# Sample attention: cached keys and cached values loaded, counted and awaited separately, with the first key transposes ahead of the query-block wait

A Trainium2 kernel in raw Bass, reviewed for correctness before it was run.

## The reference

~~~python
import math
import jax, jax.numpy as jnp
from jax import lax
import numpy as np
D_MODEL = 1024
BATCH = 1
SEQ = 512
DEPTH = 2
DEC_BATCH = 8
DEC_SEQ = 16
PAST_LEN = 256
CHUNK = 64
HEAD_DIM = 64
N_MLSTM_HEADS = 4
N_ATT_HEADS = 8
N_POOL_GROUPS = 4
POOL_GROUP_DIM = 64
POOL_WINDOWS = (2, 4, 8, 16)
POOL_HIST = 15
D_MLSTM = N_MLSTM_HEADS * HEAD_DIM
D_ATT = N_ATT_HEADS * HEAD_DIM
D_POOL = N_POOL_GROUPS * POOL_GROUP_DIM
D_MIX = D_MLSTM + D_ATT + D_POOL
N_IDX_HEADS = 4
D_IDX = 64
TOPK_MAX = 256
IDX_QBLK = 32
N_BUCKETS = 32
MAX_DISTANCE = 128
D_FF = 2816
N_EXPERTS = 8
TOP_K = 2
D_FF_EXPERT = 1408
N_DENSE = (DEPTH + 1) // 2
N_MOE = DEPTH // 2
D_IN = 4 * D_MLSTM + 2 * N_MLSTM_HEADS + 3 * D_ATT + N_IDX_HEADS * D_IDX + D_IDX + N_IDX_HEADS + D_POOL
FORGET_BIAS = 3.0
EPS = 1e-6
kernel_name = 'hybrid_streaming_mlstm_dsa_pool_step'
def _split_points():
    sizes = (D_MLSTM, D_MLSTM, D_MLSTM, D_MLSTM, N_MLSTM_HEADS, N_MLSTM_HEADS,
             D_ATT, D_ATT, D_ATT, N_IDX_HEADS * D_IDX, D_IDX, N_IDX_HEADS, D_POOL)
    return [int(s) for s in np.cumsum(sizes)[:-1]]
def _rmsnorm(x, g):
    xf = x.astype(jnp.float32)
    y = xf * lax.rsqrt(jnp.mean(xf * xf, axis=-1, keepdims=True) + EPS)
    return (y * g.astype(jnp.float32)).astype(x.dtype)
def _rel_bucket(rel):
    nb = N_BUCKETS // 2
    max_exact = nb // 2
    ret = jnp.where(rel > 0, nb, 0)
    n = jnp.abs(rel)
    nf = jnp.maximum(n, 1).astype(jnp.float32)
    large = max_exact + (jnp.log(nf / max_exact) / math.log(MAX_DISTANCE / max_exact)
                         * (nb - max_exact)).astype(jnp.int32)
    large = jnp.minimum(large, nb - 1)
    return ret + jnp.where(n < max_exact, n, large)
def _mlstm_chunk(carry, inp):
    c_mat, n_vec, m_sc = carry
    q, k, v, ig, lf = inp
    L = q.shape[2]
    b = jnp.cumsum(lf, axis=-1)
    causal = jnp.tril(jnp.ones((L, L), dtype=bool))
    d_log = jnp.where(causal, b[..., :, None] - b[..., None, :] + ig[..., None, :], -jnp.inf)
    g_log = b + m_sc[..., None]
    m_tok = jnp.maximum(g_log, jnp.max(d_log, axis=-1))
    w_intra = jnp.exp(d_log - m_tok[..., None]) * jnp.einsum('bhjd,bhsd->bhjs', q, k)
    inter = jnp.exp(g_log - m_tok)
    num = (inter[..., None] * jnp.einsum('bhvk,bhjk->bhjv', c_mat, q)
           + jnp.einsum('bhjs,bhsv->bhjv', w_intra, v))
    den = inter * jnp.einsum('bhk,bhjk->bhj', n_vec, q) + jnp.sum(w_intra, axis=-1)
    h = num / jnp.maximum(jnp.abs(den), jnp.exp(-m_tok))[..., None]
    m_new = m_tok[..., -1]
    w_state = jnp.exp(b[..., -1:] - b + ig - m_new[..., None])
    decay = jnp.exp(b[..., -1] + m_sc - m_new)
    c_new = decay[..., None, None] * c_mat + jnp.einsum('bhs,bhsv,bhsk->bhvk', w_state, v, k)
    n_new = decay[..., None] * n_vec + jnp.einsum('bhs,bhsk->bhk', w_state, k)
    return (c_new, n_new, m_new), h
def _dsa_block(q, q_idx, w_idx, q_pos, k, v, k_idx, k_pos, rel_bias, n_sel):
    f32 = jnp.float32
    dots = jnp.einsum('bqjd,bsd->bqjs', q_idx, k_idx).astype(f32) * D_IDX ** -0.5
    score = jnp.einsum('bqj,bqjs->bqs', w_idx.astype(f32), jax.nn.relu(dots))
    admissible = (k_pos[None, :] // CHUNK) <= (q_pos[:, None] // CHUNK)
    score = jnp.where(admissible[None], score, -jnp.inf)
    _, sel = lax.top_k(score, n_sel)
    sel_pos = k_pos[sel]
    ok = (sel_pos // CHUNK) <= (q_pos[None, :, None] // CHUNK)
    gather = jax.vmap(lambda kb, ib: kb[ib])
    k_sel = gather(k, sel)
    v_sel = gather(v, sel)
    logits = jnp.einsum('bqhd,bqkhd->bhqk', q, k_sel).astype(f32) * HEAD_DIM ** -0.5
    bias = rel_bias[_rel_bucket(sel_pos - q_pos[None, :, None])]
    logits = logits + jnp.moveaxis(bias, -1, 1).astype(f32)
    logits = jnp.where(ok[:, None], logits, -jnp.inf)
    probs = jax.nn.softmax(logits, axis=-1).astype(v.dtype)
    return jnp.einsum('bhqk,bqkhd->bqhd', probs, v_sel)
def _pool_mix(u, hist, w_pool_l, scale_l):
    f32 = jnp.float32
    B, T, _ = u.shape
    if hist is None:
        prefix = jnp.zeros((B, POOL_HIST, D_POOL), u.dtype)
        n_hist = 0
    else:
        prefix = hist.astype(u.dtype)
        n_hist = POOL_HIST
    u_ext = jnp.concatenate([prefix, u], axis=1)
    cs = jnp.cumsum(u_ext.astype(f32), axis=1)
    cs = jnp.concatenate([jnp.zeros((B, 1, D_POOL), f32), cs], axis=1)
    t = jnp.arange(T)
    groups = []
    for g, w in enumerate(POOL_WINDOWS):
        sl = slice(g * POOL_GROUP_DIM, (g + 1) * POOL_GROUP_DIM)
        win_sum = cs[:, POOL_HIST + 1:, sl] - cs[:, POOL_HIST + 1 - w:POOL_HIST + 1 - w + T, sl]
        count = jnp.minimum(t + 1 + n_hist, w).astype(f32)
        groups.append(win_sum / count[None, :, None] - u[..., sl].astype(f32))
    pooled = jnp.stack(groups, axis=2)
    mixed = jnp.einsum('btgc,gcd->btgd', pooled, w_pool_l.astype(f32)).reshape(B, T, D_POOL)
    mixed = mixed * scale_l.astype(f32)
    return mixed.astype(u.dtype), u_ext[:, -POOL_HIST:]
def _token_mixers(h, l, hist, p):
    f32 = jnp.float32
    B, T, _ = h.shape
    z = h @ p['w_in'][l]
    mq, mk, mv, mo, mi, mf, aq, ak, av, iq, ik, iw, pu = jnp.split(z, _split_points(), axis=-1)
    def heads(t):
        return t.reshape(B, T, N_MLSTM_HEADS, HEAD_DIM).transpose(0, 2, 1, 3).astype(f32)
    q_m = heads(mq)
    k_m = heads(mk) * HEAD_DIM ** -0.5
    v_m = heads(mv)
    b_g = p['b_gates'][l].astype(f32)
    ig = (mi.astype(f32) + b_g[:N_MLSTM_HEADS]).transpose(0, 2, 1)
    lf = jax.nn.log_sigmoid(mf.astype(f32) + b_g[N_MLSTM_HEADS:]).transpose(0, 2, 1)
    if hist is None:
        nc = T // CHUNK
        def chunks(t):
            return jnp.moveaxis(t.reshape(t.shape[:2] + (nc, CHUNK) + t.shape[3:]), 2, 0)
        init = (jnp.zeros((B, N_MLSTM_HEADS, HEAD_DIM, HEAD_DIM), f32),
                jnp.zeros((B, N_MLSTM_HEADS, HEAD_DIM), f32),
                jnp.zeros((B, N_MLSTM_HEADS), f32))
        (c_new, n_new, m_new), hs = lax.scan(
            _mlstm_chunk, init, (chunks(q_m), chunks(k_m), chunks(v_m), chunks(ig), chunks(lf)))
        hs = jnp.moveaxis(hs, 0, 2).reshape(B, N_MLSTM_HEADS, T, HEAD_DIM)
    else:
        init = (hist[3].astype(f32), hist[4].astype(f32), hist[5].astype(f32))
        (c_new, n_new, m_new), hs = _mlstm_chunk(init, (q_m, k_m, v_m, ig, lf))
    h_mlstm = jax.nn.sigmoid(mo.astype(f32)) * hs.transpose(0, 2, 1, 3).reshape(B, T, D_MLSTM)
    q_a = aq.reshape(B, T, N_ATT_HEADS, HEAD_DIM)
    k_a = ak.reshape(B, T, N_ATT_HEADS, HEAD_DIM)
    v_a = av.reshape(B, T, N_ATT_HEADS, HEAD_DIM)
    q_i = iq.reshape(B, T, N_IDX_HEADS, D_IDX)
    if hist is None:
        n_sel = min(TOPK_MAX, T // 4)
        pos = jnp.arange(T)
        nb = T // IDX_QBLK
        def blocks(t):
            return jnp.moveaxis(t.reshape((B, nb, IDX_QBLK) + t.shape[2:]), 1, 0)
        def one_block(args):
            qb, qib, wb, pb = args
            return _dsa_block(qb, qib, wb, pb, k_a, v_a, ik, pos, p['rel_bias'], n_sel)
        att = lax.map(one_block, (blocks(q_a), blocks(q_i), blocks(iw), pos.reshape(nb, IDX_QBLK)))
        att = jnp.moveaxis(att, 0, 1).reshape(B, T, D_ATT)
    else:
        past = hist[0].shape[1]
        k_all = jnp.concatenate([hist[0].astype(k_a.dtype), k_a], axis=1)
        v_all = jnp.concatenate([hist[1].astype(v_a.dtype), v_a], axis=1)
        kidx_all = jnp.concatenate([hist[2].astype(ik.dtype), ik], axis=1)
        n_sel = min(TOPK_MAX, (past + T) // 4)
        att = _dsa_block(q_a, q_i, iw, past + jnp.arange(T), k_all, v_all, kidx_all,
                         jnp.arange(past + T), p['rel_bias'], n_sel).reshape(B, T, D_ATT)
    h_pool, pool_new = _pool_mix(pu, None if hist is None else hist[6],
                                 p['w_pool'][l], p['pool_scale'][l])
    mix = jnp.concatenate([h_mlstm.astype(h.dtype), att.astype(h.dtype), h_pool], axis=-1)
    out = mix @ p['w_out'][l]
    return out, (k_a, v_a, ik, c_new, n_new, m_new, pool_new)
def _swiglu(x, wa, wb, wc):
    return (jax.nn.silu(x @ wa) * (x @ wb)) @ wc
def _moe(h, w_router, b_router, we1, we3, we2):
    f32 = jnp.float32
    B, T, D = h.shape
    x = h.reshape(B * T, D)
    logits = (x @ w_router).astype(f32) + b_router.astype(f32)
    top_v, top_i = lax.top_k(logits, TOP_K)
    gates = jax.nn.softmax(top_v, axis=-1)
    comb = jnp.sum(jax.nn.one_hot(top_i, N_EXPERTS, dtype=f32) * gates[..., None], axis=1)
    y = jnp.zeros(x.shape, f32)
    for e in range(N_EXPERTS):
        y = y + comb[:, e:e + 1] * _swiglu(x, we1[e], we3[e], we2[e]).astype(f32)
    return y.astype(h.dtype).reshape(B, T, D)
def _layer(x, c, l, hist, p):
    B = x.shape[0]
    mod = (jax.nn.silu(c) @ p['w_ada'][l] + p['b_ada'][l]).reshape(B, 6, D_MODEL)
    sh1, sc1, g1, sh2, sc2, g2 = [mod[:, i, None, :] for i in range(6)]
    h = _rmsnorm(x, p['norm_g'][l, 0]) * (1 + sc1) + sh1
    mix, st = _token_mixers(h, l, hist, p)
    x = x + g1 * mix
    h = _rmsnorm(x, p['norm_g'][l, 1]) * (1 + sc2) + sh2
    j = l // 2
    if l % 2 == 0:
        ffn = _swiglu(h, p['w1'][j], p['w3'][j], p['w2'][j])
    else:
        ffn = _moe(h, p['w_router'][j], p['b_router'][j], p['we1'][j], p['we3'][j], p['we2'][j])
    x = x + g2 * ffn
    return x, st
def _trunk(x, c, hists, p):
    states = []
    for l in range(DEPTH):
        hist = None if hists is None else tuple(s[l] for s in hists)
        x, st = _layer(x, c, l, hist, p)
        states.append(st)
    y = _rmsnorm(x, p['final_g'])
    stacked = [jnp.stack([st[i] for st in states], axis=0) for i in range(7)]
    return y, stacked
def setup_inputs(seed: int = 0) -> dict:
    key = jax.random.key(seed)
    keys = list(jax.random.split(key, 40))
    counter = [0]
    def nrm(shape, scale=1.0):
        k = keys[counter[0]]
        counter[0] += 1
        return jax.random.normal(k, shape, jnp.float32) * scale
    D = D_MODEL
    inputs = {
        'x_prompt': nrm((BATCH, SEQ, D)),
        'x_sample': nrm((DEC_BATCH, DEC_SEQ, D)),
        'c_prompt': nrm((BATCH, D)),
        'c_sample': nrm((DEC_BATCH, D)),
        'cache_k': nrm((DEPTH, DEC_BATCH, PAST_LEN, N_ATT_HEADS, HEAD_DIM)),
        'cache_v': nrm((DEPTH, DEC_BATCH, PAST_LEN, N_ATT_HEADS, HEAD_DIM)),
        'cache_kidx': nrm((DEPTH, DEC_BATCH, PAST_LEN, D_IDX)),
        'state_C': nrm((DEPTH, DEC_BATCH, N_MLSTM_HEADS, HEAD_DIM, HEAD_DIM), 0.5),
        'state_n': nrm((DEPTH, DEC_BATCH, N_MLSTM_HEADS, HEAD_DIM)),
        'state_m': nrm((DEPTH, DEC_BATCH, N_MLSTM_HEADS)),
        'state_pool': nrm((DEPTH, DEC_BATCH, POOL_HIST, D_POOL)),
        'rel_bias': nrm((N_BUCKETS, N_ATT_HEADS), 0.5),
        'norm_g': 1.0 + nrm((DEPTH, 2, D), 0.02),
        'w_ada': nrm((DEPTH, D, 6 * D), 0.5 * D ** -0.5),
        'b_ada': nrm((DEPTH, 6 * D), 0.02),
        'w_in': nrm((DEPTH, D, D_IN), D ** -0.5),
        'b_gates': jnp.concatenate([nrm((DEPTH, N_MLSTM_HEADS), 0.1),
                                    FORGET_BIAS + nrm((DEPTH, N_MLSTM_HEADS), 0.1)], axis=-1),
        'w_pool': nrm((DEPTH, N_POOL_GROUPS, POOL_GROUP_DIM, POOL_GROUP_DIM), POOL_GROUP_DIM ** -0.5),
        'pool_scale': 1.0 + nrm((DEPTH, D_POOL), 0.02),
        'w_out': nrm((DEPTH, D_MIX, D), D_MIX ** -0.5),
        'w1': nrm((N_DENSE, D, D_FF), D ** -0.5),
        'w3': nrm((N_DENSE, D, D_FF), D ** -0.5),
        'w2': nrm((N_DENSE, D_FF, D), D_FF ** -0.5),
        'w_router': nrm((N_MOE, D, N_EXPERTS), D ** -0.5),
        'b_router': nrm((N_MOE, N_EXPERTS), 0.01),
        'we1': nrm((N_MOE, N_EXPERTS, D, D_FF_EXPERT), D ** -0.5),
        'we3': nrm((N_MOE, N_EXPERTS, D, D_FF_EXPERT), D ** -0.5),
        'we2': nrm((N_MOE, N_EXPERTS, D_FF_EXPERT, D), D_FF_EXPERT ** -0.5),
        'final_g': 1.0 + nrm((D,), 0.02),
    }
    return inputs
def reference(x_prompt, x_sample, c_prompt, c_sample, cache_k, cache_v, cache_kidx,
              state_C, state_n, state_m, state_pool, rel_bias, norm_g, w_ada, b_ada,
              w_in, b_gates, w_pool, pool_scale, w_out, w1, w3, w2, w_router, b_router,
              we1, we3, we2, final_g):
    p = {'rel_bias': rel_bias, 'norm_g': norm_g, 'w_ada': w_ada, 'b_ada': b_ada,
         'w_in': w_in, 'b_gates': b_gates, 'w_pool': w_pool, 'pool_scale': pool_scale,
         'w_out': w_out, 'w1': w1, 'w3': w3, 'w2': w2, 'w_router': w_router,
         'b_router': b_router, 'we1': we1, 'we3': we3, 'we2': we2, 'final_g': final_g}
    y_prompt, sp = _trunk(x_prompt, c_prompt, None, p)
    hists = (cache_k, cache_v, cache_kidx, state_C, state_n, state_m, state_pool)
    y_sample, ss = _trunk(x_sample, c_sample, hists, p)
    return (y_prompt, y_sample,
            sp[0], sp[1], sp[2], sp[3], sp[4], sp[5], sp[6],
            ss[0], ss[1], ss[2], ss[3], ss[4], ss[5], ss[6])
_drawn_inputs = setup_inputs
def setup_inputs(seed=0):
    import zlib
    import numpy as np
    out = dict(_drawn_inputs(seed))
    spreads = {}
    factors = {'pool_scale': 4.941, 'b_router': 5.067, 'final_g': 2.933}
    for name, (base, spread) in spreads.items():
        noise = np.random.default_rng([zlib.crc32(name.encode()), seed]).standard_normal(out[name].shape)
        drawn = base * np.exp(spread * noise) if base else spread * noise
        out[name] = __import__('jax').numpy.asarray(drawn.astype(out[name].dtype))
    for name, factor in factors.items():
        out[name] = (out[name] * factor).astype(out[name].dtype)
    return out
~~~

## The kernel before

This version passed the check below.

Parts that the change does not touch are left out, as marked.

~~~python
import math
from contextlib import ExitStack
import numpy as np
import concourse.bass as bass
from concourse import mybir
P = 128
D = 1024
KD = D // P
TP = 512
NB, TS = 8, 16
T = TP + NB * TS
NT = T // P
NTP = TP // P
DEPTH = 2
PAST = 256
NH, HD = 8, 64
NPAIR = NH // 2
MH = 4
IH = 4
HIST = 15
KEYS_S = PAST + TS
SEL_P = min(256, TP // 4)
SEL_S = min(256, KEYS_S // 4)
FE = 1408
NF = FE // P
NE = 8
RIDERS = 32
PASS = P + RIDERS
LEAST_RIDDEN = LEAST_PLAIN = 3
LEAST_PASSES = NE
MOST_RIDDEN = (2 * T - NE) // PASS + NE
MOST_PASSES = MOST_RIDDEN + LEAST_RIDDEN
MAX_PASSES = MOST_PASSES + 1
HALF = T // 2
EPS = 1e-6
NEG = -1e30
INADM = -2e38
MARK = -3e38
SCALE = HD ** -0.5
NBUK = 32
NREL = 640
PADS = TP + NB * (TS + 1)
C_MQ, C_MK, C_MV, C_MO, C_MI = 0, 256, 512, 768, 1024
C_AQ, C_AK, C_AV, C_IQ, C_IK, C_IW, C_PU = 1032, 1544, 2056, 2568, 2824, 2888, 2892
NSLOT = 4
SLOT = 2816
REGION = 16384
SCRATCH = 4684
KEY_COLS = 100
AT_F, AT_I = 64, 96
Z_CHUNKS = ["ik", "iq", "mv", "mo", "av0", "av1", "mq", "mk", "aq0", "aq1", "ak0", "ak1", "pu"]
OUT_CHUNKS = 4
ADA_FIRST = 8
ADA_LATER = [{"index": 5, "prompt_att": 11, "sample_att": 8}, {"index": 3, "prompt_att": 5, "sample_att": 8}]
ADA_MIX = [sum(x.values()) for x in ADA_LATER]
assert ADA_FIRST + sum(ADA_MIX) == 24 * DEPTH
INDEX_UNITS = {("mo", 1): (1, (0, 1)), ("mo", 3): (1, (2, 3)), ("mq", 0): (2, (0, 1)), ("mq", 1): (2, (2, 3)),
               ("aq1", 0): (3, (0, 1)), ("aq1", 1): (3, (2, 3))}
INDEX_ROUNDS = {("av0", 0): (1, 0, 3), ("av0", 2): (1, 3, 6), ("av0", 4): (1, 6, 9),
# ... lines 60 to 63 left out
UP_CHUNKS = [(0, (0,)), (0, (1,))] + [(f, (0, 1)) for f in range(1, NF)]
W2_CHUNKS = [2, 2, 2, 2]
EXPERT_CHUNKS = len(UP_CHUNKS) + len(W2_CHUNKS)
NPLACE = 9
AHEAD = 4
UP_ROWS, DOWN_ROWS = 2 * KD, NF
PASS_ROWS = UP_ROWS + DOWN_ROWS
assert PASS_ROWS % NPLACE == 0
UP_ORDER = [(k, which) for which in range(2) for k in range(KD)]
PARTS = [(0, 512), (512, 1024), (1024, FE)]
RIDER_COLS = 3 * P
RIDER_AT = (0, RIDER_COLS, 2 * RIDER_COLS, FE - RIDER_COLS)
PART_ORDER = (2, 0, 1)
LOOK = 5
RIDER_BLOCK = [(f // 3, f % 3) for f in range(9)] + [(3, f - 8) for f in range(9, NF)]
TRIPS_AT, RIDDEN_TRIPS_AT = 31, 30
CHUNK_DMAS = [len(w) for _, w in UP_CHUNKS] + [1] * len(W2_CHUNKS)
CHUNK_FLOATS = [KD * len(w) * P for _, w in UP_CHUNKS] + [NF * b * P for b in W2_CHUNKS]
assert EXPERT_CHUNKS % NSLOT == 0 and sum(W2_CHUNKS) == KD
STAGES = ["ada"]
# ... lines 84 to 86 left out
SQUARES_BEFORE = {"ada": 0, "out0": 9, "dense": 18, "out1": 34}
ADDED_BEFORE = {"ada": 0, "out0": 6, "dense": 12, "out1": 24}
RESIDUALS_BEFORE = {"out0": 0, "dense": 8, "out1": 24}
FIRST_LOADS, CONST_LOADS = 7, 14
TOK_OUTS = 5 + NB
# ... lines 92 to 163 left out
def build(nc, a, c, o, d):
# ... lines 165 to 169 left out
    ACT = mybir.ActivationFunctionType
    ALU = mybir.AluOpType
    AX = mybir.AxisListType.X
    ctx = ExitStack()
    with ctx:
        def sb(name, shape):
            return ctx.enter_context(nc.sbuf_tensor(name, shape, F32))
        def sem(name):
            return ctx.enter_context(nc.semaphore(name))
# ... lines 179 to 183 left out
        XT = sb("residual_t", [P, KD, T])
        MOD = sb("modulation_t", [P, DEPTH, 6 * KD, 1 + NB])
        VEC = sb("vectors_t", [P, 2 * P])
# ... lines 187 to 191 left out
        spread = ctx.enter_context(nc.sbuf_tensor("spread", [P, NB, P], BF16))
        ident_masks = ctx.enter_context(nc.sbuf_tensor("ident_masks", [P, P], BF16))
# ... lines 194 to 197 left out
        SEL = sb("selected_p", [P, 1280])
        SELS = sb("selected_s", [P, KEYS_S])
        BS = sb("bias_s", [P, KEYS_S])
        SLOT1, SLOT2 = (ctx.enter_context(nc.sbuf_tensor(x, [P, NT], I32)) for x in ("slot1", "slot2"))
        TABLE = ctx.enter_context(nc.sbuf_tensor("token_table", [P, 2, MAX_PASSES], I32))
        PASSES = ctx.enter_context(nc.sbuf_tensor("passes", [1, 32], I32))
        IDX = ctx.enter_context(nc.sbuf_tensor("pass_tokens", [P, 2], I32))
        NOTE = ctx.enter_context(nc.sbuf_tensor("wait_carriers", [P, 2], F32))
        CT9 = sb("conditions_t", [P, KD, 32])
        SUM4 = sb("group_sums", [P, 1 + NB])
        hidden_memory = nc.sbuf_tensor("hidden_t", [P, KD, T], F32)
        HT = hidden_memory.__enter__()
        scratch_memory = nc.sbuf_tensor("scratch", [P, SCRATCH], F32)
        TMP = scratch_memory.__enter__()
        mix_memory = nc.sbuf_tensor("mix_t", [P, KD, T], F32)
        MIX = mix_memory.__enter__()
        ring_memory = nc.sbuf_tensor("weight_ring", [P, NSLOT, SLOT], F32)
        WR = ring_memory.__enter__()
        region_memory = nc.sbuf_tensor("region", [P, REGION], F32)
        REG = region_memory.__enter__()
        FILL_X = ident[:, 0:HD].bitcast(BF16)
        FILL_Y = spread[:, 0:4, :].rearrange("p b t -> p (b t)")
        MASK_P, MASK_S = SEL[:, 0:640].bitcast(BF16), SELS[:, 0:KEYS_S // 2].bitcast(BF16)
        V_ADA, V_NORM, V_FIN, V_POOL = 0, DEPTH * 6 * KD, P, P + KD
# ... lines 222 to 238 left out
        AQ, AK = r(NPAIR, T), r(NPAIR, T)
        mlstm_at = NPAIR * T * 2
        MQ, MK = r(2, T), r(2, T)
        MQ_MK = REG[:, mlstm_at:mlstm_at + 4 * T]
        IQ, IK = r(2, T), r(T)
        AV = r(NT, NH * HD)
        MVA = r(NT, MH, HD + 1)
        MO = r(NT, MH * HD)
        mva_at = mlstm_at + 7 * T + NT * NH * HD
        MVA_MO = REG[:, mva_at:mva_at + NT * MH * (2 * HD + 1)]
        PUP, PUS = r(2, HIST + TP), r(2, NB, HIST + TS)
        IWT = r(NT, IH)
        r = carver(REG)
        _, DENSE_PRODUCT, _, SG = r(NF, HALF), r(NF, HALF), r(2, SLOT), r(2, HALF)
        r = carver(REG)
        _, _, _, PRODUCT, SGM = r(FE), r(6, FE), r(2 * NF, P), r(FE), r(FE)
        SGM_RIDERS, PRODUCT_RIDERS = r(RIDER_COLS), r(RIDER_COLS)
        h = carver(HTf)
        GR, YB = h(D), h(D)
        HRB = carver(MIX[:, :, :].rearrange("p k t -> p (k t)"))(NT, D)
        r = carver(MIX[:, :, :].rearrange("p k t -> p (k t)"))
        _, XR, ACTR, GR_RIDERS, YB_RIDERS = r(2 * KD, P), r(KD, RIDERS), r(3, P), r(D), r(D // 4)
        GATE_ROWS, GATES_SPREAD = h(2, D), h(KD, P)
        FINAL_ROW = SEL[:, 0:D]
        r = carver(REG)
        YA, YC = r(NT, D), r(NT, D)
        GATE_DIAGONALS = r(2, NT, P)
        r = carver(REG)
        XIN, CIN, ROWS = r(NT, D), r(D, parts=1 + NB), r(2, P)
        BROW, BUK, RBT = r(NH, NREL), r(NREL), r(NH)
        SPREAD_IN = r(NB, P)
# ... lines 270 to 272 left out
        CH, DC, DCX = g(2, 12, parts=MH), g(12, parts=MH), g(MH, 12, parts=MH)
        RW = carver(REG)(3, T, parts=MH)
        tail = [carver(WR[:, s, KD * 256:]) for s in range(NSLOT)]
        AR, ML, MT = (tail[s](PADS, parts=MH) for s in range(3))
        TOK, DEC = tail[0](NT, 4, MH), tail[1](MH, 12)
        RLP = carver(PUP[:, :, :].rearrange("p k t -> p (k t)"))(2, TP)
        SC, TOP8 = TMP[:, 2 * KD * 256:2 * KD * 256 + TP], TMP[:, 2 * KD * 256 + TP:2 * KD * 256 + TP + 8]
        g = carver(TMP)
        MQM, CPR, CTP = g(2, NB, P), g(MH, HD, parts=HD + 1), g(2, HD + 1)
        NMX, DM = g(MH, P, parts=MH), [g(MH, P), tail[3](MH, P)]
        NUM, T1 = g(MH, HD + 1), g(MH, HD + 1)
        REC, HTM, KW = g(MH), g(MH * HD), g(MH, HD)
        m = carver(MIXf)
        CS = m(NB, MH, HD, parts=HD + 1)
        CTS, KWM = m(NB, 2, HD + 1), m(NB, HD)
        h = carver(HTf)
        KIC, KIT, ADA_ROWS = h(NB * 2, 2, HD), h(NB, KEYS_S), h(2, 256)
        KWM = [KWM, ADA_ROWS.rearrange("p h n -> p (h n)").rearrange("p (b k) -> p b k", k=HD)]
        SAMPLE_BANKS = (7, 0, 1, 2)
        g = carver(TMP)
        QM, _, RL = MQM, g(2 * NB * P + 512), g(2, TP)
        g = carver(TMP)
        BH, PT = g(4, TP), g(2, 2, 4, P)
        NMR, SUMR, PROMPT_ROWS = g(2, 2), g(2, 2), g(2, 256)
        LG = [WR[:, 0:2, KD * 256:KD * 256 + TP], WR[:, 2:4, KD * 256:KD * 256 + TP],
              HTf[:, 4 * D:4 * D + 2 * TP].rearrange("p (h t) -> p h t", h=2)]
        h = carver(HTf)
        KVS = [h(2, 2, NH * HD), h(2, 2, NH * HD)]
        QB = h(NB, NPAIR, 2 * TS)
        for flat in (MQ_MK, MVA_MO):
            KVS.append(carver(flat)(2, 2, NH * HD))
        m, e = carver(MIX67), carver(IQ[:, :, :].rearrange("p a b -> p (a b)"))
        VNW = [c_(NH * HD) for c_ in (m, m, e, e)]
        KV_PLACES = len(KVS)
        g = carver(TMP)
        KTB, LGS, PRS, PTS = g(2, NPAIR, KEYS_S), g(2, KEYS_S), g(2, KEYS_S), g(2, 3, P)
        NMR2, SUMR2, SAMPLE_ROWS = g(2), g(2), g(2, 256)
        PO = carver(SEL)(2, T)
        WINDOWS = [WR[:, s, KD * 256:KD * 256 + HIST + TP] for s in range(NSLOT)]
        h = carver(HTf)
        PHI, WP = h(2, P, parts=NB * HIST), h(2, HD)
        KOUT, KIO, PUO = h(NT, NH * HD), h(NT, HD), h(2, 2 * P)
        g = carver(TMP)
        NTS, _ = g(P), g(2 * TP)
        SWA, SWB, SWC, SWD = g(2, NB, HIST + TS), g(2, NB, HIST + TS), g(NB, HIST + TS), g(NB, HIST + TS)
        POOL_ROWS = g(2, P)
        g = carver(MQ_MK)
        XGS, DENSE_XGS = (x.rearrange("p (k t) -> p k t", k=KD) for x in (REG[:, 3400:3400 + KD * P], TMP[:, 3072:3072 + KD * P]))
        g = carver(REG[:, 13312:])
        SS, SQ, DENSE_NTS, DIAG, NT2 = g(T), g(T), g(P), g(NT, P), g(2, TP)
        ROOTS = DIAG.rearrange("p t j -> p (t j)")
        ROOT, SQUARES, TOKEN_ROOT = (VEC[:, 160 + NT * i:160 + NT * (i + 1)] for i in range(3))
# ... lines 325 to 327 left out
        BRB, WRT, BEFORE, PNUM, TOKF = g(NE), g(KD, 32), g(P), g(MOST_PASSES + 1, parts=1), g(NT)
        MS, MSUM, SLOT_OF, S12 = g(NT, NE), g(NT + 1, NE), g(NT, NE), g(2, NT)
        S1F, S2F = S12[:, 0, :], S12[:, 1, :]
        LOGT, SNUM, PFIRST, REST = g(T), g(PASS), g(MAX_PASSES + 1), g(2, NT)
        REACHED, OF_PASS, OF_REST = g(2, NT, MAX_PASSES + 1), g(2, NT, MAX_PASSES), g(2, NT, PASS)
        CNT, OVER, BEYOND = g(NE), g(NE), g(NE)
        OF_KIND, CUM, OFF, PASSES_OF = g(2, NE), g(2, NE), g(2, NE), g(2)
        BEHIND, STEPS, PLAIN_SLOT = g(NT, NE), g(NT, NE), g(NT, NE)
        ETAB, ETABF, TRIPSF = g(2, MOST_PASSES + 1, NE, parts=1), g(2, MOST_PASSES + 1, parts=1), g(2, parts=1)
# ... lines 337 to 341 left out
        lower_memory = nc.sbuf_tensor("hidden_lower_parts", [P, KD, T], F32R)
        ZL = lower_memory.__enter__()
        z_memory = nc.sbuf_tensor("z_weights_upper", [P, SCRATCH], F32R)
        z_weights = z_memory.__enter__()
        Z_WHI = carver(z_weights)(2, KD * 256)
        z = carver(z_weights)
        _, HI_IN_SCRATCH = z(SCRATCH - 3 * FE), z(3, FE)
        upper_memory = nc.sbuf_tensor("upper_parts", [P, KD, T], F32R)
        ZH = upper_memory.__enter__()
        r = carver(ZH[:, :, :].rearrange("p k t -> p (k t)"))
        XH, XL = r(KD, HALF), r(KD, HALF)
        r = carver(ZH[:, :, :].rearrange("p k t -> p (k t)"))
        XGH, XGL = r(KD, P), r(KD, P)
        ring_memory = nc.sbuf_tensor("weights_lower", [P, NSLOT, SLOT], F32R)
        WRL = ring_memory.__enter__()
        region_memory = nc.sbuf_tensor("region_split", [P, REGION], F32R)
        REGR = region_memory.__enter__()
        r = carver(REGR)
        _, HI_IN_REGION, ACTH, ACTL = r(FE), r(6, FE), r(NF, P), r(NF, P)
        r = carver(REGR)
        DENSEH, DENSEL, DENSE_WHI = r(NF, HALF), r(NF, HALF), r(2, SLOT)
        r = carver(REGR)
        MIXH, OUT_WHI = r(KD, T), r(2, KD * 256)
        MIXL = ZH
# ... lines 366 to 371 left out
        skipped = nc.sbuf_tensor("before_expert_ring", [P, before_ring], F32)
        skipped.__enter__()
        ring_memory = nc.sbuf_tensor("expert_ring", [P, NPLACE, FE], F32)
        ER = ring_memory.__enter__()
        ring_memory.__exit__(None, None, None)
        skipped.__exit__(None, None, None)
        ctx.enter_context(nc.sbuf_tensor("before_expert_lower", [P, before_ring], F32))
        ERL = ctx.enter_context(nc.sbuf_tensor("expert_lower", [P, NPLACE, FE], F32R))
        ctx.enter_context(nc.sbuf_tensor("after_expert_lower", [P, NSLOT * SLOT + REGION - NPLACE * FE], F32))
        PS = ctx.enter_context(nc.psum_tensor("banks", [P, 8, 512], F32))
# ... lines 382 to 385 left out
        weights_in = [sem(f"weights_in{s}") for s in range(NSLOT)]
        weights_used = sem("weights_used")
        conditions_in, sample_turned = sem("conditions_in"), sem("sample_turned")
        x_in, consts_in, bias_out, bias_in = sem("x_in"), sem("consts_in"), sem("bias_out"), sem("bias_in")
        silu_c_ready, bias_row_ready, ada_ready = sem("silu_c_ready"), sem("bias_row_ready"), sem("ada_ready")
        offsets_ready = sem("offsets_ready")
        squares_ready, squares_added, residual_ready = sem("squares_ready"), sem("squares_added"), sem("residual_ready")
        root_ready, diag_ready = sem("root_ready"), sem("diag_ready")
        scaled_ready, modulated = sem("scaled_ready"), sem("modulated")
        sample_modulated = sem("sample_modulated")
        gates_in, state_in, state_out = sem("gates_in"), sem("state_in"), sem("state_out")
        key_half_ready, gate_rows_used, keys_twice = sem("key_half_ready"), sem("gate_rows_used"), sem("keys_twice")
        forget_abs_ready, softplus_ready = sem("forget_abs_ready"), sem("softplus_ready")
        exponents_ready, gates_ready, decay_rows_ready = sem("exponents_ready"), sem("gates_ready"), sem("decay_rows_ready")
        masked_q_ready = sem("masked_q_ready")
        intra_logs_ready = sem("intra_logs_ready")
        max_rows_ready, decays_log_ready, decays_ready = sem("max_rows_ready"), sem("decays_log_ready"), sem("decays_ready")
        pool_rows_ready = sem("pool_rows_ready")
        intra_ready, key_weights_ready, h_ready, state_ready = sem("intra_ready"), sem("key_weights_ready"), sem("h_ready"), sem("state_ready")
        kidx_in, kidx_t_ready = sem("kidx_in"), sem("kidx_t_ready")
        relu_ready, relu_used = sem("relu_ready"), sem("relu_used")
        bias_head_in = [sem("bias_head_in0"), sem("bias_head_in1")]
        bias_head_used = sem("bias_head_used")
        probs_turned = sem("probs_turned")
        logits_ready, exp_ready, probs_ready, pv_done = sem("logits_ready"), sem("exp_ready"), sem("probs_ready"), sem("pv_done")
        q_blocks_ready = sem("q_blocks_ready")
        kv_in = [sem(f"kv_in{s}") for s in range(4)]
        kv_t_done, k_t_ready = sem("kv_t_done"), sem("k_t_ready")
        pool_in, pooled_ready = sem("pool_in"), sem("pooled_ready")
        small_rows_ready = sem("small_rows_ready")
        k_rows_ready, tok_out = sem("k_rows_ready"), sem("tok_out")
        k_rows_out = [sem("k_rows_out0"), sem("k_rows_out1")]
        router_in, pair_diff_ready, pair_exp_ready = sem("router_in"), sem("pair_diff_ready"), sem("pair_exp_ready")
        silu_ready, ffn_act_ready = sem("silu_ready"), sem("ffn_act_ready")
        h_rows_ready, h_rows_out = sem("h_rows_ready"), sem("h_rows_out")
        logits_out, one_hots_ready, table_ready = sem("logits_out"), sem("one_hots_ready"), sem("table_ready")
        masks_ready, slots_ready = sem("masks_ready"), sem("slots_ready")
        gates_summed, ups_summed = sem("gates_summed"), sem("ups_summed")
        silu_made, product_made = sem("silu_made"), sem("product_made")
        gathered_in, tokens_copied, tokens_known = sem("gathered_in"), sem("tokens_copied"), sem("tokens_known")
        weights_rounded, weights_split = sem("weights_rounded"), sem("weights_split")
        expert_in = [sem(f"expert_in{s}") for s in range(NPLACE)]
        expert_used, expert_rounded, expert_split = sem("expert_used"), sem("expert_rounded"), sem("expert_split")
        rows_turned, rows_rounded, rows_split = sem("rows_turned"), sem("rows_rounded"), sem("rows_split")
        product_turned, moe_product_rounded, product_split = sem("product_turned"), sem("moe_product_rounded"), sem("product_split")
        down_summed, moe_y_ready = sem("down_summed"), sem("moe_y_ready")
        riders_in, riders_turned, riders_ready = sem("riders_in"), sem("riders_turned"), sem("riders_ready")
        rows_ridden = sem("rows_ridden")
        rider_silu_made, rider_product_made = sem("rider_silu_made"), sem("rider_product_made")
        rider_product_turned, rider_product_ready = sem("rider_product_turned"), sem("rider_product_ready")
        rider_y_ready, rider_y_out = sem("rider_y_ready"), sem("rider_y_out")
        z_hidden_rounded, z_hidden_split = sem("z_hidden_rounded"), sem("z_hidden_split")
        hidden_rounded, hidden_split = sem("hidden_rounded"), sem("hidden_split")
# ... lines 439 to 446 left out
        K_ROWS = (3, 2)
        UNITS = z_units()
        before = [1] * ADA_FIRST
        Z_DMAS = [4 if name == "ik" else 1 for name in Z_CHUNKS]
        Z_FLOATS = [KD * (KEY_COLS if name == "ik" else 256) for name in Z_CHUNKS]
        Z_AT, Z_DMAS_BEFORE = [], []
        for l in range(DEPTH):
# ... lines 454 to 456 left out
            if l % 2 == 0:
                DENSE_AT, DENSE_DMAS = len(before), [sum(before[s::NSLOT]) for s in range(NSLOT)]
                before += CHUNK_DMAS * 4
                DENSE_AFTER = [sum(before[s::NSLOT]) for s in range(NSLOT)]
        EXPERTS_AT = len(before)
        DMAS_BEFORE = [sum(before[s::NSLOT]) for s in range(NSLOT)]
        STATE_INS = 16 * 2
        STATE_OUTS = 2 * 16 * 3
        PAIR_UNITS = NPAIR * NTP
        tiles = lambda t: slice(t * P, (t + 1) * P)
        halves = lambda half: slice(half * HALF, (half + 1) * HALF)
        SAMPLE = slice(TP, T)
# ... lines 469 to 473 left out
        EARLY_ROWS = [(t, half) for t in range(NT) for half in range(2)][:5]
        LATE_ROWS = [(t, half) for t in range(NT) for half in range(2)][5:] + [("gates", i, half) for i in range(2) for half in range(2)]
        KEPT_BY = ["dve", "dve", "act", "act", "act", "act", "dve", "dve", "dve"]
# ... lines 477 to 591 left out
        def _(pool):
            def load(s, *pairs):
                for dst, src in pairs:
                    pool.dma_start(dst, src).then_inc(s, 16)
            def after(stage):
                pool.wait_ge(stage_done, 3 * (STAGES.index(stage) + 1))
            load(conditions_in,
                 (CIN[0:1, :], a["c_prompt"]), (CIN[1:1 + NB, :], a["c_sample"]), (ident[:, :], c["ident"]),
                 (ROWS[0:V_NORM, 0, :], a["b_ada"].rearrange("l (k p) -> (l k) p", p=P)),
                 (ROWS[V_NORM:P, 0, :], a["norm_g"].rearrange("l i (k p) -> (l i k) p", p=P)),
                 (ROWS[0:KD, 1, :], a["final_g"].rearrange("(k p) -> k p", p=P)),
                 (ROWS[KD:KD + 2 * DEPTH, 1, :], a["pool_scale"].rearrange("l (k p) -> (l k) p", p=P)))
            load(consts_in,
                 *((BUK[32 * g:32 * (g + 1), :], c["bucket"]) for g in range(4)),
                 *((RBT[32 * g:32 * (g + 1), :], a["rel_bias"]) for g in range(4)),
                 (SPREAD_IN, c["spread"]), (causal[:, :, :], c["causal"]), (batch_of[:, :], c["batch_of"]),
                 (delta4[:, :, :], c["delta4"]), (inv_win[:, :], c["inv_win"]), (win_fix[:, :, :], c["win_fix"]))
            def load_gates(l):
                load(gates_in, (M0, a["state_m"][l, :, :].rearrange("b h -> h b")),
                     (BGI, a["b_gates"][l, 0:MH].rearrange("(h one) -> h one", one=1)),
                     (BGF, a["b_gates"][l, MH:].rearrange("(h one) -> h one", one=1)))
            load_gates(0)
            pool.wait_ge(bias_row_ready, 1)
            load(bias_out, (bias_rows.rearrange("h p i -> p h i"), BROW[:, :, :]))
            pool.wait_ge(bias_out, 16)
            for hd in range(NH):
                load(bias_in, (BS[hd * TS:(hd + 1) * TS, :],
                               bass.AP(bias_rows.tensor, hd * P * NREL + TP - 1 - PAST, [[NREL - 1, TS], [1, KEYS_S]])))
            for l in range(DEPTH):
                pool.wait_ge(gate_rows_used, l + 1)
                load(keys_twice, (IK[HD:P, :], IK[0:HD, :]))
                after(f"z{l}")
                load(state_in,
                     (CS[0:HD, :, :, :], a["state_C"][l, :, :, :, :].rearrange("b h v k -> v b h k")),
                     (CS[HD:HD + 1, :, :, :], a["state_n"][l:l + 1, :, :, :]))
                if l + 1 < DEPTH:
                    load_gates(l + 1)
                kidx = a["cache_kidx"][l, :, :, :].rearrange("b (t p) d -> p (b t) d", p=P)
                load(kidx_in, (KIC[:, :, 0, :], kidx), (KIC[:, :, 1, :], kidx))
                if l == 0:
                    spare = d["y_rows"][LEAST_PASSES * PASS:, :].rearrange("(r t p) n -> r p t n", r=4, t=4)
                    filler = XT[0:spare.shape[1], :, :].rearrange("p k t -> p (k t)")[:, 0:4 * D].rearrange("p (t n) -> p t n", n=D)
                    load(spare_filled, *((spare[r, :, :, :], filler) for r in range(3)))
                    seats = d["y_rows"][0:LEAST_PASSES * PASS, :].rearrange("(i p) n -> p i n", p=PASS)[P:, :, :]
                    load(spare_filled, *((seats[:, at:at + 4, :], filler[0:RIDERS, :, :]) for at in (0, 4)))
                    load(rider_y_out, (spare[3, :, :, :], filler))
                after(f"mlstm{l}")
                load(state_out,
                     (o["new_C_prompt"][l, 0, :, :, :].rearrange("h v k -> v h k"), CPR[0:HD, :, :]),
                     (o["new_n_prompt"][l:l + 1, 0, :, :], CPR[HD:HD + 1, :, :]),
                     (o["new_m_prompt"][l, 0, :].rearrange("(h one) -> h one", one=1), MT[:, TP - 1:TP]),
                     (o["new_C_sample"][l, :, :, :, :].rearrange("b h v k -> v b h k"), CS[0:HD, :, :, :]),
                     (o["new_n_sample"][l:l + 1, :, :, :], CS[HD:HD + 1, :, :, :]),
                     (o["new_m_sample"][l, :, :].rearrange("b h -> h b"), MT[:, TP + TS::TS + 1]))
                pool.wait_ge(state_out, STATE_OUTS * (l + 1))
                if l == 0:
                    pool.wait_ge(spare_filled, 80)
                    pool.wait_ge(rider_y_out, 16)
                after(f"index{l}")
                def load_kv(b):
                    place = b % KV_PLACES
                    load(kv_in[place],
                         (KVS[place][:, 0, :, :], a["cache_k"][l, b, :, :, :].rearrange("(t p) h d -> p t (h d)", p=P)),
                         (KVS[place][:, 1, :, :], a["cache_v"][l, b, :, :, :].rearrange("(t p) h d -> p t (h d)", p=P)),
                         (VNW[place][0:TS, :], AV[b * TS:(b + 1) * TS, NTP, :]))
                for pair in range(NPAIR):
                    if pair == 1:
                        for b in range(KV_PLACES):
                            load_kv(b)
                    u = l * NPAIR + pair
                    if u >= 2:
                        pool.wait_ge(bias_head_used, u - 1)
                    for hd in (2 * pair, 2 * pair + 1):
                        load(bias_head_in[pair % 2], (BH[:, hd % 4, :],
                             bass.AP(bias_rows.tensor, hd * P * NREL + P - 1, [[NREL - 1, P], [1, TP]])))
                after(f"prompt_att{l}")
                for b in range(KV_PLACES, NB):
                    pool.wait_ge(kv_t_done, l * NB + b - KV_PLACES + 1)
                    pool.wait_ge(pv_done, l * (PAIR_UNITS + NB) + PAIR_UNITS + b - KV_PLACES + 1)
                    load_kv(b)
                load(tok_out,
                     (o["new_v_prompt"][l, 0, :, :, :].rearrange("(t p) h d -> p t (h d)", p=P), AV[:, 0:NTP, :]),
                     (o["new_v_sample"][l, :, :, :, :].rearrange("b t h d -> (b t) (h d)"), AV[:, NTP, :]))
                after(f"sample_att{l}")
                load(pool_in,
                     (PHI[:, :, :], a["state_pool"][l, :, :, :].rearrange("b t (k c) -> (b t) k c", c=P)),
                     (WP[0:HD, :, :], a["w_pool"][l, 0::2, :, :].rearrange("k c d -> c k d")),
                     (WP[HD:P, :, :], a["w_pool"][l, 1::2, :, :].rearrange("k c d -> c k d")))
                for t in range(NT):
                    pool.wait_ge(k_rows_ready, l * NT + t + 1)
                    dst = (o["new_k_prompt"][l, 0, tiles(t), :, :].rearrange("t h d -> t (h d)") if t < NTP
                           else o["new_k_sample"][l, :, :, :, :].rearrange("b t h d -> (b t) (h d)"))
                    load(k_rows_out[t % 2], (dst, KOUT[:, t, :]))
                pool.wait_ge(small_rows_ready, l + 1)
                load(tok_out,
                     (o["new_kidx_prompt"][l, 0, :, :].rearrange("(t p) d -> p t d", p=P), KIO[:, 0:NTP, :]),
                     (o["new_kidx_sample"][l, :, :, :].rearrange("b t d -> (b t) d"), KIO[:, NTP, :]),
                     (o["new_pool_prompt"][l, 0, :, :], PUO[P - HIST:P, 0, :]))
                for b in range(NB):
                    load(tok_out, (o["new_pool_sample"][l, b, :, :], PUO[(b + 1) * TS - HIST:(b + 1) * TS, 1, :]))
                if l % 2:
                    after(f"out{l}")
                    load(router_in,
                         (WRT[:, :, 0:NE], a["w_router"][l // 2, :, :].rearrange("(k p) e -> p k e", p=P)),
                         (BRB[:, :], a["b_router"][l // 2:l // 2 + 1, :].broadcast_to([P, NE])),
                         (BEFORE[:, :], c["before"]), (PNUM[:, :], c["pass_numbers"]), (TOKF[:, :], c["token_ids"]),
                         (SNUM[:, :], c["slot_numbers"]), (PFIRST[:, :], c["pass_firsts"]),
                         (FINAL_ROW, a["final_g"].rearrange("(one n) -> one n", one=1).broadcast_to([P, D])))
                    for t in range(NT):
                        pool.wait_ge(h_rows_ready, t + 1)
                        load(h_rows_out if t < NTP else moe_y_out, (d["h_rows"][tiles(t), :], HRB[:, t, :]))
                    pool.wait_ge(table_ready, 1)
                    pool.wait_ge(h_rows_out, 16 * NTP)
# ... lines 705 to 772 left out
        def _(pe):
# ... lines 774 to 814 left out
            def loop_starts():
                holder[:] = [None] * 8
                for _, s in signals.values():
                    wait(s, n.value(s.name))
            wait(conditions_in, 16 * FIRST_LOADS)
# ... lines 820 to 920 left out
            for l in range(DEPTH):
# ... lines 922 to 1121 left out
                turned = False
                for u in range(PAIR_UNITS + 3):
                    if u < PAIR_UNITS:
                        pair, t = divmod(u, NTP)
                        w = P * (t + 1)
# ... lines 1127 to 1139 left out
                    v = u - 2
                    if 0 <= v < PAIR_UNITS:
                        t = v % NTP
                        claim(4, 5)
                        take(probs_ready)
                        for half in range(2):
                            for j in range(t + 1):
                                ins = tr(PS[:, 4 + half, tiles(j)], LG[v % 3][:, half, tiles(j)])
                        pts[v] = hand(ins, "act", 4, 5)
                        turned = True
                    v = u - 3
                    if v >= 0:
                        pair, t = divmod(v, NTP)
                        b = 6
                        if t == 0:
                            claim(b)
                        wait(*pts[v])
                        for j in range(t + 1):
                            for half in range(2):
                                hd = 2 * pair + half
                                ins = mm(PS[half * HD:(half + 1) * HD, b, tiles(t)], AV[:, j, hd * HD:(hd + 1) * HD],
                                         PT[:, v % 2, half, j, :], j == 0, j == t)
                                if turned:
                                    ins.then_inc(probs_turned, 1)
                                    turned = False
                        ins.then_inc(pv_done, 1)
                        if t == NTP - 1:
                            hand(pe.drain(), "act", b)
                    if u < ADA_LATER[l]["prompt_att"]:
                        ada_products(7)
                stage(f"prompt_att{l}")
                take(q_blocks_ready)
                def turn_keys(u):
                    take(kv_in[u % KV_PLACES], 48)
                    claim(0, 1)
                    for kt in range(2):
                        for pair in range(NPAIR):
                            ins = tr(PS[:, kt, tiles(pair)], KVS[u % KV_PLACES][:, 0, kt, tiles(pair)])
                    hand(ins, "act", 0, 1)
                    pe.drain().then_inc(kv_t_done, 1)
                turn_keys(0)
                for u in range(NB + 2):
                    v = u - 2
                    if v >= 0:
                        if v == 0:
                            claim(6, 7)
                        wait(*pts[v])
                        values = [KVS[v % KV_PLACES][:, 1, 0, :], KVS[v % KV_PLACES][:, 1, 1, :], VNW[v % KV_PLACES]]
                        for pair in range(NPAIR):
                            at = slice((v * NPAIR + pair) * TS, (v * NPAIR + pair + 1) * TS)
                            for kt in range(3):
                                for half in range(2):
                                    hd = 2 * pair + half
                                    ins = mm(PS[half * HD:(half + 1) * HD, 6, at], values[kt][:, hd * HD:(hd + 1) * HD],
                                             PTS[:, v % 2, kt, hd * TS:(hd + 1) * TS], kt == 0, kt == 2)
                        ins.then_inc(pv_done, 1)
                    if u < NB:
                        b = 2 + u % 2
                        claim(b)
                        fill(b)
                        take(k_t_ready)
                        mm(PS[:, b, 0:KEYS_S], spread[:, u, :], MASK_S, True, False)
                        for pair in range(NPAIR):
                            at = slice(pair * 2 * TS, (pair + 1) * 2 * TS)
                            ins = mm(PS[at, b, 0:KEYS_S], QB[:, u, pair, :], KTB[:, u % 2, pair, :], False, True)
                        hand(ins, "dve", b)
                        if 1 <= u <= ADA_LATER[l]["sample_att"]:
                            ada_turn(SAMPLE_ROWS, 7)
                        if u + 1 < NB:
                            turn_keys(u + 1)
                    v = u - 1
                    if 0 <= v < NB:
                        b = 4 + v % 2
# ... lines 1213 to 1258 left out
                MIXED, POOLED = range(6), range(6, KD)
# ... lines 1260 to 1625 left out
        def _(act):
# ... lines 1627 to 1734 left out
            for l in range(DEPTH):
# ... lines 1736 to 1840 left out
                act.wait_ge(state_out, STATE_OUTS * (l + 1))
                for u in range(PAIR_UNITS + 3):
                    if 1 <= u <= ADA_LATER[l]["prompt_att"]:
                        ada_vectors(ada_done, 7)
                        ada_done += 1
                    v = u - 2
                    if 0 <= v < PAIR_UNITS:
                        t = v % NTP
                        take(for_act)
                        if v >= 2:
                            act.wait_ge(pv_done, l * (PAIR_UNITS + NB) + v - 1)
                        drained(copy(PT[:, v % 2, :, 0:t + 1, :],
                                     PS[:, 4:6, 0:P * (t + 1)].rearrange("p h (k t) -> p h k t", t=P)))
                    v = u - 3
                    if v >= 0 and v % NTP == NTP - 1:
                        pair = v // NTP
                        take(for_act)
                        drained(copy(MIX[:, 2 + pair, 0:TP], PS[:, 6, :]))
                    if u < PAIR_UNITS:
                        w = P * (u % NTP + 1)
                        take(logits_ready)
# ... lines 1862 to 1875 left out
                for u in range(NB + 1):
# ... lines 1877 to 1882 left out
                    if v >= 0:
                        take(for_act)
                        if v >= 2:
                            act.wait_ge(pv_done, l * (PAIR_UNITS + NB) + PAIR_UNITS + v - 1)
                        copy(PTS[0:TS, v % 2, 2, :], PS[0:TS, 4 + v % 2, 2 * P:3 * P])
                        drained(copy(PTS[:, v % 2, 0:2, :], PS[:, 4 + v % 2, 0:2 * P].rearrange("p (k t) -> p k t", t=P)))
# ... lines 1889 to 2146 left out
        def _(dve):
# ... lines 2148 to 2232 left out
            for l in range(DEPTH):
# ... lines 2234 to 2481 left out
                def normalise(pr, sums):
                    take(exp_ready)
                    link(v.reciprocal(sums, sums))
                    v.tensor_scalar(pr, pr, sums, None, ALU.mult).then_inc(probs_ready, 1)
                for u in range(PAIR_UNITS + 1):
                    if u < PAIR_UNITS:
                        pair, t = divmod(u, NTP)
                        r, w = u % 2, P * (t + 1)
# ... lines 2490 to 2493 left out
                        if u >= 3:
                            dve.wait_ge(probs_turned, l * PAIR_UNITS + u - 2)
                        take(for_dve)
                        for half in range(2):
# ... lines 2498 to 2513 left out
                for half in range(2):
                    at = slice(half * HD, (half + 1) * HD)
                    for pair in range(NPAIR):
                        ins = copy(QB[at, :, pair, half * TS:(half + 1) * TS], by_batch(AQ[at, pair, SAMPLE]))
                ins.then_inc(q_blocks_ready, 1)
                def prompt_windows(step):
                    k, step = divmod(step, 4)
                    A, B, C, E = WINDOWS[2 * k], WINDOWS[2 * k + 1], WINDOWS[0], WINDOWS[1]
# ... lines 2522 to 2638 left out
                if l % 2:
# ... lines 2640 to 2668 left out
                    RIDDEN_OF, PLAIN_OF = OF_KIND[:, 0, :], OF_KIND[:, 1, :]
# ... lines 2670 to 2923 left out
_INS = ["x_prompt", "x_sample", "c_prompt", "c_sample", "cache_k", "cache_v", "cache_kidx", "state_C", "state_n",
        "state_m", "state_pool", "rel_bias", "norm_g", "w_ada", "b_ada", "w_in", "b_gates", "w_pool", "pool_scale",
        "w_out", "w1", "w3", "w2", "w_router", "b_router", "we1", "we3", "we2", "final_g"]
_STATES = lambda b, s: [("new_k", (DEPTH, b, s, NH, HD)), ("new_v", (DEPTH, b, s, NH, HD)), ("new_kidx", (DEPTH, b, s, HD)),
                        ("new_C", (DEPTH, b, MH, HD, HD)), ("new_n", (DEPTH, b, MH, HD)), ("new_m", (DEPTH, b, MH)),
                        ("new_pool", (DEPTH, b, HIST, 2 * P))]
_OUTS = ([("y_prompt", (1, TP, D)), ("y_sample", (NB, TS, D))]
         + [(f"{n}_prompt", s) for n, s in _STATES(1, TP)] + [(f"{n}_sample", s) for n, s in _STATES(NB, TS)])
def kernel(**inputs):
# ... lines 2933 to 2938 left out
    for name in _INS:
        x = _np.ascontiguousarray(inputs[name])
        arrays[f"in_{name}"] = x
        a[name] = nc.dram_tensor(f"in_{name}", x.shape, _mybir.dt.from_np(x.dtype), kind="ExternalInput").ap()
    for name, x in shape_constants().items():
        arrays[f"const_{name}"] = x
        c[name] = nc.dram_tensor(f"const_{name}", x.shape, _mybir.dt.from_np(x.dtype), kind="ExternalInput").ap()
    for name, shape in _OUTS:
        o[name] = nc.dram_tensor(f"out_{name}", shape, _mybir.dt.float32, kind="ExternalOutput").ap()
    f32, i32 = _mybir.dt.float32, _mybir.dt.int32
    d = {name: nc.dram_tensor(name, shape, dt, kind="Internal").ap() for name, shape, dt in (
# ... lines 2950 to 2955 left out
~~~

## The change

The change lets cached keys for a later batch reach SBUF as soon as the earlier batch's keys in that place have been transposed, rather than after its value products. The four `kv_in` semaphores become four `keys_in` (one DMA per load) and four `values_in` (two DMAs per load), and the Pool queue issues refills in the order in which the places come free. TensorE waits for keys before transposing and for values only before the value matmuls. It also transposes batch 0's keys before waiting for the query blocks, to hide that wait.

~~~diff
--- before.py
+++ after.py
@@ -408,9 +408,9 @@
         bias_head_used = sem("bias_head_used")
         probs_turned = sem("probs_turned")
         logits_ready, exp_ready, probs_ready, pv_done = sem("logits_ready"), sem("exp_ready"), sem("probs_ready"), sem("pv_done")
         q_blocks_ready = sem("q_blocks_ready")
-        kv_in = [sem(f"kv_in{s}") for s in range(4)]
+        keys_in, values_in = [sem(f"keys_in{s}") for s in range(4)], [sem(f"values_in{s}") for s in range(4)]
         kv_t_done, k_t_ready = sem("kv_t_done"), sem("k_t_ready")
         pool_in, pooled_ready = sem("pool_in"), sem("pooled_ready")
         small_rows_ready = sem("small_rows_ready")
         k_rows_ready, tok_out = sem("k_rows_ready"), sem("tok_out")
@@ -647,29 +647,37 @@
                 if l == 0:
                     pool.wait_ge(spare_filled, 80)
                     pool.wait_ge(rider_y_out, 16)
                 after(f"index{l}")
-                def load_kv(b):
+                def load_keys(b):
                     place = b % KV_PLACES
-                    load(kv_in[place],
-                         (KVS[place][:, 0, :, :], a["cache_k"][l, b, :, :, :].rearrange("(t p) h d -> p t (h d)", p=P)),
+                    load(keys_in[place],
+                         (KVS[place][:, 0, :, :], a["cache_k"][l, b, :, :, :].rearrange("(t p) h d -> p t (h d)", p=P)))
+                def load_values(b):
+                    place = b % KV_PLACES
+                    load(values_in[place],
                          (KVS[place][:, 1, :, :], a["cache_v"][l, b, :, :, :].rearrange("(t p) h d -> p t (h d)", p=P)),
                          (VNW[place][0:TS, :], AV[b * TS:(b + 1) * TS, NTP, :]))
                 for pair in range(NPAIR):
                     if pair == 1:
                         for b in range(KV_PLACES):
-                            load_kv(b)
+                            load_keys(b)
+                            load_values(b)
                     u = l * NPAIR + pair
                     if u >= 2:
                         pool.wait_ge(bias_head_used, u - 1)
                     for hd in (2 * pair, 2 * pair + 1):
                         load(bias_head_in[pair % 2], (BH[:, hd % 4, :],
                              bass.AP(bias_rows.tensor, hd * P * NREL + P - 1, [[NREL - 1, P], [1, TP]])))
                 after(f"prompt_att{l}")
-                for b in range(KV_PLACES, NB):
-                    pool.wait_ge(kv_t_done, l * NB + b - KV_PLACES + 1)
-                    pool.wait_ge(pv_done, l * (PAIR_UNITS + NB) + PAIR_UNITS + b - KV_PLACES + 1)
-                    load_kv(b)
+                for what, b in (("keys", 4), ("keys", 5), ("keys", 6), ("values", 4), ("keys", 7), ("values", 5),
+                                ("values", 6), ("values", 7)):
+                    if what == "keys":
+                        pool.wait_ge(kv_t_done, l * NB + b - KV_PLACES + 1)
+                        load_keys(b)
+                    else:
+                        pool.wait_ge(pv_done, l * (PAIR_UNITS + NB) + PAIR_UNITS + b - KV_PLACES + 1)
+                        load_values(b)
                 load(tok_out,
                      (o["new_v_prompt"][l, 0, :, :, :].rearrange("(t p) h d -> p t (h d)", p=P), AV[:, 0:NTP, :]),
                      (o["new_v_sample"][l, :, :, :, :].rearrange("b t h d -> (b t) (h d)"), AV[:, NTP, :]))
                 after(f"sample_att{l}")
@@ -1167,23 +1175,24 @@
                             hand(pe.drain(), "act", b)
                     if u < ADA_LATER[l]["prompt_att"]:
                         ada_products(7)
                 stage(f"prompt_att{l}")
-                take(q_blocks_ready)
                 def turn_keys(u):
-                    take(kv_in[u % KV_PLACES], 48)
+                    take(keys_in[u % KV_PLACES], 16)
                     claim(0, 1)
                     for kt in range(2):
                         for pair in range(NPAIR):
                             ins = tr(PS[:, kt, tiles(pair)], KVS[u % KV_PLACES][:, 0, kt, tiles(pair)])
                     hand(ins, "act", 0, 1)
                     pe.drain().then_inc(kv_t_done, 1)
                 turn_keys(0)
+                take(q_blocks_ready)
                 for u in range(NB + 2):
                     v = u - 2
                     if v >= 0:
                         if v == 0:
                             claim(6, 7)
+                        take(values_in[v % KV_PLACES], 32)
                         wait(*pts[v])
                         values = [KVS[v % KV_PLACES][:, 1, 0, :], KVS[v % KV_PLACES][:, 1, 1, :], VNW[v % KV_PLACES]]
                         for pair in range(NPAIR):
                             at = slice((v * NPAIR + pair) * TS, (v * NPAIR + pair + 1) * TS)
~~~

## The check

The check is the build for the chip, then a run in the instruction-level simulator with its race detector on. The run must end, and the outputs must be finite and agree with the reference within bounds. The ways it can end:

A. it passes
B. a data race: two accesses to the same memory (SBUF, PSUM or DRAM) that nothing orders, a PSUM bank conflict among them
C. a semaphore race: a wait that different increments can meet, or an increment or clear that is not ordered with a wait and can change what the wait sees
D. deadlock or hang: instructions wait on each other for ever, whether the build finds the cycle, the simulator stops, or the run times out
E. NaN or inf turns up in an output or on the way
F. wrong values: finite, but they differ from the reference by more than the check allows
G. a read of memory that was never written or still holds another tile's data, or an access out of bounds
H. the build refuses the kernel: no space, an operand or instruction that the hardware rules do not allow, or a check of the builder such as low-precision accumulation
I. the chip stops the program with an error

## The review, before the run

**Refilling a key place while the old batch is in use (highest risk).** `load_keys(b)` now waits only for `kv_t_done >= l*NB + b - 3`.
- The old code also waited for `pv_done`, so `kv_t_done` alone carries this ordering for the first time.
- It is raised by `pe.drain().then_inc(kv_t_done, 1)` after the eight transposes. These are the only readers of `KVS[place][:, 0]` in sight.
- A drain is a true completion point; the Trainium skill's PSUM page says it waits for the engine to go idle, unlike a nop.
- `turn_keys` runs for 0 and then for `u + 1 < NB`, which is 8 per layer, matching `l * NB`.
- The key DMA writes index 0 and the value matmuls still in flight read index 1, so the bytes are disjoint.

**Refilling a value place.** `load_values(b)` waits for `pv_done` at `PAIR_UNITS + b - 3`, the old number. That increment sits on the last matmul that reads `KVS[...][:, 1]` and `VNW` for batch b-4. The dropped `kv_t_done` wait was implied, because `pv(v)` follows `turn_keys(v+1)` in TensorE's program.

**Increments against waits.**
- `load` adds 16 per pair. Keys have one pair and `take(keys_in[...], 16)`; values have two and `take(values_in[...], 32)`.
- Each place is filled twice per layer (b and b+4) and taken twice per layer, so the running counts stay level over both layers.
- A second fill is issued only after work that follows the first fill's wait on TensorE. No wait can therefore be met by a mixture of two fills. Both value DMAs must land in full for 32.

**Deadlock.** Pool order is k4, k5, k6, v4, k7, v5, v6, v7.
- k4, k5 and k6 need transposes 0, 1 and 2. These are made before the loop, at u=0 and at u=1.
- v4 needs `pv(0)`, early in u=2. k7 needs transpose 3, late in u=2.
- v5, v6 and v7 need `pv(1)`, `pv(2)` and `pv(3)`, at u=3, 4 and 5.
- TensorE first needs k4 at u=3, k5 at u=4, k6 at u=5, v4 and k7 at u=6, and v5 at u=7. Every producer wait is met earlier than its consumer, so there is no cycle.

**Moving `take(q_blocks_ready)` (least trusted place).** ACT's copy of transpose 0 into `KTB` can now run before VectorE finishes `QB`.
- `KTB` is TMP 0..2175, over `BH` (0..2047) and the start of `PT` (2048..4095).
- VectorE's `BH` reads for unit 15 come before that unit's `logits_ready`, which ACT takes in the prompt loop. TensorE has also taken `probs_ready` for unit 15 before it reaches `turn_keys(0)`.
- `PT`'s last reader is the `v = 15` matmul, earlier in TensorE's order than the hand-over to ACT. The old order from `q_blocks_ready` was therefore redundant here.
- `QB` is HTf 4096..5119, over `LG[2]`. `turn_keys(0)` reads HTf 0..1023 only. The first matmul that reads `QB` is still after the take.

**PSUM.** Banks 0 and 1 are taken through `claim(0, 1)`, which waits for their last reader whatever the position of the other wait. Banks 2 to 7 keep their order.

**First loads of a layer.** Keys and values for b = 0..3 go out at `pair == 1`, after the index stage as before, in the same DMA order. `VNW` places and shapes are unchanged.

**Uninitialised reads.** Values were formerly covered by the 48 taken in `turn_keys`. They are now covered by `take(values_in[v % KV_PLACES], 32)` ahead of the matmuls that read `values`.

**Build.** Four more semaphores bring the visible ones to about 129, below the 256 on the core, of which some are reserved; some declarations are not shown. A leftover use of `kv_in` in omitted code would stop the build, but every use in the shown parts was replaced.

**Numerics.** Operands, masks and accumulation flags do not change.

Chances: A 90%, B 4%, C 1%, D 1%, E 0.5%, F 1%, G 0.5%, H 1.5%, I 0.5%.

Forecast: A.

## The result

The version passed the check. It also gave the right result on a Trainium2 chip.

## Why

The change passes because each narrower wait still covers every reader of the bytes it protects, and each semaphore counts only the DMAs its waiter needs.

**Key refills.** `load_keys(b)` waits only for `pool.wait_ge(kv_t_done, l * NB + b - KV_PLACES + 1)`. For b = 4 in layer 0 the value is 1. That increment comes from `pe.drain().then_inc(kv_t_done, 1)`, after the eight transposes that read `KVS[...][:, 0]` for batch 0. The dropped `pv_done` wait guarded index 1 and `VNW`, and a key load writes neither. Without the `+ 1`, the first refill would wait for 0 and could overwrite keys still being transposed.

**Value refills.** `load_values(b)` keeps the old `pv_done` number. A layer raises `pv_done` by 16 prompt units and 8 sample units, so b = 4 in layer 0 waits for 17. The 17th increment is on the last value matmul of batch 0. With `kv_t_done` as its only guard, the load could replace values that batch 0's products had yet to read.

**Split semaphores.** Keys bring one increment of 16 and are taken with `take(keys_in[u % KV_PLACES], 16)`. Values bring two, taken with `take(values_in[v % KV_PLACES], 32)`. Had both kept one semaphore with a first wait of 16, increments of the value DMAs could have met the wait for keys. The Trainium skill's page "DMA: Bandwidth & Descriptors" warns of this: DMAs in flight on a shared semaphore can fill each other's count. Here a place's second fill is issued only after TensorE work that follows the wait for its first, so no wait mixes two fills.

**The value wait itself.** Formerly 48 in `turn_keys` covered the values as well. With 16 there, the new take before the value matmuls covers `KVS[...][:, 1]` and `VNW`. Without it the matmuls could read bytes still arriving.

**Order on the Pool queue.** Pool waits in program order, so one early wait blocks all later loads.
- Keys 4, 5 and 6 need transposes 0, 1 and 2, which TensorE issues before the loop, at u = 0 and at u = 1. Their own transposes come at u = 3, 4 and 5.
- Values 4 need the products at u = 2 and are read at u = 6.
- Keys 7 need transpose 3, issued at u = 2, and are transposed at u = 6.
- Values 5, 6 and 7 need the products at u = 3, 4 and 5, and are read at u = 7, 8 and 9.

Every release precedes its use. Had the list put values 7 ahead of keys 4, Pool would have waited for the products at u = 5 while TensorE, already at u = 3, waited for keys 4 behind that load. That would be a deadlock (not run).

**The moved `take(q_blocks_ready)`.** Of the work that used to follow it, only `turn_keys(0)` now precedes it, and that reads `KVS[0]`, not `QB`. The result goes to `KTB[:, 0]`, which is TMP 0 to 1087 and lies wholly inside `BH`. ACT takes `logits_ready` for the last prompt unit before it reaches the sample loop, so the copy follows VectorE's use of `BH` if that use precedes the signal. The first matmul on `QB` is still below the take.

**Not settled.** The bodies of `take`, `claim` and `hand`, and the lines that read `BH`, are left out above. The pass says their ordering holds, but not which line supplies it. No run with a part left out is shown, and no timing is given, so any gain in speed is open.

## On a chip

A simulator pass does not show every order in which a chip's DMA engines may finish; the version also gave the right result on a Trainium2 chip, which closes the question for the run made but not for every timing. That a DMA's full increment of 16 means all its data has landed rests on the Trainium skill's page "DMA: Bandwidth & Descriptors"; that the waits ask for full counts rests on the code.

## The review in hindsight

The forecast was right. The deciding step was to separate the two halves of a place: "The key DMA writes index 0 and the value matmuls still in flight read index 1, so the bytes are disjoint." With the drain behind `kv_t_done`, this shows why the `pv_done` wait could go from the key refills. The table of waits by value of u then closed the deadlock, and the count of 16 and 32 per fill closed the semaphore question.

One small imprecision stands in the least trusted place. The review defended the early copy against all of `KTB`, "over `BH` (0..2047) and the start of `PT`". The early transpose is batch 0's, so it fills only `KTB[:, 0]`, columns 0 to 1087. `PT` begins at 2048, and the only half of `KTB` that reaches it is `KTB[:, 1]`, first written for batch 1, whose transposes still come after the take. The `PT` argument was unneeded, though it does no harm to the conclusion.

## What to carry to other kernels

When one load is split into two with their own semaphores, list for each half the readers of its bytes, and check that the refill wait and the data wait both cover that list. Add up the increments per fill against each take, and make sure no second fill can start before the first fill's wait has passed. Where one queue issues refills in a fixed order, write down the loop trip that releases each refill and the trip that needs it. When a wait is moved later, work out the exact columns that the newly early instructions touch and find what else orders them.
